# A change to a kernel

A Trainium2 kernel in raw Bass. Each change is traced through the code before it is run; then its result is given, and at the end why.

## The inputs

From the reference program:

~~~python
D_MODEL = 1024
BATCH = 1
SEQ = 256
DEPTH = 2
N_MIXERS = 2
N_RWKV_LAYERS = (DEPTH + 1) // 2
N_DSA_LAYERS = DEPTH // 2
N_META = 16
D_FF = 2816
NORM_EPS = 1e-6
HEAD_DIM = 64
ROPE_DIM = HEAD_DIM // 4
ROPE_THETA = 500000.0
RWKV_HEADS = D_MODEL // HEAD_DIM
D_DECAY_LORA = 64
D_AAA_LORA = 64
D_GATE_LORA = 160
RWKV_LN_EPS = 64e-5
ATT_HEADS = D_MODEL // HEAD_DIM
ATT_KV_HEADS = 4
ATT_GROUP = ATT_HEADS // ATT_KV_HEADS
IDX_HEADS = 8
IDX_DIM = 64
TOPK_MAX = 256
Q_BLOCK = 128
ATT_Q_W = ATT_HEADS * HEAD_DIM
ATT_KV_W = ATT_KV_HEADS * HEAD_DIM
IDX_Q_W = IDX_HEADS * IDX_DIM
ATT_SPLITS = (ATT_Q_W, ATT_Q_W + ATT_KV_W, ATT_Q_W + 2 * ATT_KV_W,
              ATT_Q_W + 2 * ATT_KV_W + IDX_Q_W, ATT_Q_W + 2 * ATT_KV_W + IDX_Q_W + IDX_DIM)
ATT_IN_W = ATT_Q_W + 2 * ATT_KV_W + IDX_Q_W + IDX_DIM + IDX_HEADS
DEPTH_2 = 1
HEAD_DIM_A = 64
N_HEADS_A = 8
WIDTH_A = N_HEADS_A * HEAD_DIM_A
DILATED_BRANCHES = ((128, 1), (512, 4), (2048, 16))
N_HEADS_B = 8
def setup_inputs(seed=0):
    out = dict(first_inputs(seed))
    for name, value in second_inputs(seed + 1).items():
        if name != "x":
            out[name + "_2"] = value
    return out
def setup_inputs(seed=0):
    import zlib
    import numpy as np
    out = dict(_drawn_inputs(seed))
    spreads = {}
    factors = {'rk_w1': 3.436,
     'rk_w2': 3.603,
     'rk_k_k': 3.227,
     'rk_lnx_g': 2.735,
     'at_q_g': 8.0,
     'at_k_g': 8.0,
     'norm_mix_g_2': 3.861,
     'qnorm_a_g_2': 8.0,
     'knorm_a_g_2': 7.873,
     'cq_norm_g_2': 8.0,
     'ckv_norm_g_2': 7.044,
     'qnorm_b_g_2': 8.0,
     'knorm_b_g_2': 8.0,
     'norm_ffn_g_2': 4.856}
    for name, (base, spread) in spreads.items():
        noise = np.random.default_rng([zlib.crc32(name.encode()), seed]).standard_normal(out[name].shape)
        drawn = base * np.exp(spread * noise) if base else spread * noise
        out[name] = __import__('jax').numpy.asarray(drawn.astype(out[name].dtype))
    for name, factor in factors.items():
        out[name] = (out[name] * factor).astype(out[name].dtype)
    return out
~~~

## The kernel

This version passes the check below. Parts that the changes do not touch are left out, as marked.

~~~python
import math
from contextlib import ExitStack, contextmanager
import numpy as np
import concourse.bass as bass
from concourse import mybir
F32 = mybir.dt.float32
F32R = mybir.dt.float32r
I32 = mybir.dt.int32
ALU = mybir.AluOpType
ACT = mybir.ActivationFunctionType
AX = mybir.AxisListType
D = 1024
KC = D // 128
META = 16
SEQ = 256
T = META + SEQ
# ... lines 17 to 25 left out
CH = 32
NCH = 9
NB = 3
TP = NB * BLK
# ... lines 30 to 46 left out
U0, G0, UN, GN, UW = {}, {}, {}, {}, {}
_u = _g = 0
for _name, _n, _m, _w in STAGES:
    U0[_name], G0[_name], UN[_name], GN[_name], UW[_name] = _u, _g, _n, _m, _w
# ... lines 51 to 58 left out
VEC = {}
# ... lines 60 to 64 left out
    VEC[_name] = _c
    _c += _n
NVEC = _c
# ... lines 68 to 138 left out
class Link:
    def __init__(self, eng, sem):
        self.eng, self.sem, self.n, self.i, self.per = eng, sem, 0, None, 0
    def value(self):
        return self.n if self.i is None else self.i * self.per + self.n
    def do(self, ins):
        ins.then_inc(self.sem, 1)
        self.n += 1
    def sync(self):
        self.eng.wait_ge(self.sem, self.value())
    def __call__(self, ins):
        self.do(ins)
        self.sync()
    @contextmanager
    def loop(self, times, per):
        first = self.n
        with self.eng.Fori(0, times) as i:
            self.i, self.per = i, per
            yield i
            assert self.n - first == per, f"steps {self.n - first}, not {per}"
        self.i = None
        self.n = first + per * times
# ... lines 161 to 175 left out
X0, XM0 = {}, {}
_x = _m = 0
for _name, _n in SPLITS:
    X0[_name], XM0[_name] = _x, _m
# ... lines 180 to 187 left out
def build(nc, t):
    ctx = ExitStack()
    with ctx:
# ... lines 191 to 200 left out
        def sem(name):
            return ctx.enter_context(nc.semaphore(name))
# ... lines 203 to 208 left out
        ident = keep("ident", [128, 128])
        ones = keep("ones", [128, 128])
        bo64 = keep("bo64", [128, 128])
        sel = keep("sel", [128, 88])
        vec = keep("vec", [128, NVEC])
        ss = keep("ss", [128, T])
        rstd = keep("rstd", [128, T])
# ... lines 216 to 218 left out
        xh, xl = [None, None], [None, None]
        xh[0] = xr("xh0", [128, KC, T], F32R)
        xl[0] = xr("xl0", [128, KC, T], F32R)
        after_x0 = xr.here
        xh[1] = xr("xh1", [128, KC, T], F32R)
        xl[1] = xr("xl1", [128, KC, T], F32R)
# ... lines 225 to 232 left out
        sq = ff("sq", [128, 2, 2, T])
        xg = ff("xg", [128, 2, 2, T])
# ... lines 235 to 255 left out
        R_ = rk("R_", [128, KC, TP])
# ... lines 257 to 276 left out
        L_ = QQ = [sc(f"L{e}", [96, TP]) for e in range(4)]
        LT = [sc(f"LT{e}", [96, TP]) for e in range(4)]
        xx_at = sc.here
        XX = [sc(f"XX{e}", [96, TP]) for e in range(4)]
# ... lines 281 to 311 left out
        b2 = Region(after_x1)
        qka = b2("qka", [128, 8, SEQ])
        vat = b2("vat", [128, 2, 512])
        craw = b2("craw", [128, 8, SEQ])
        krope = b2("krope", [128, SEQ])
        cxf_at = b2.here
        qkb = b2("qkb", [96, 16, SEQ])
        vbt = b2("vbt", [128, 2, 512])
        bias = b2("bias", [128, 8, 256])
# ... lines 321 to 326 stand in the diff
        ang = b2("ang", [128, SEQ])
        red = b2("red", [128, SEQ])
        freq = b2("freq", [128, 2])
        distt = b2("distt", [33, 384])
        relb = b2("relb", [33, 8, 128])
        bt = b2("bt", [128, 2, SEQ])
        cvr = b2("cvr", [128, 2, SEQ])
        csq = Region(cxf_at + 4 * 8 * SEQ)("csq", [128, 8, SEQ])
        cxf = Region(cxf_at)("cxf", [128, 8, SEQ])
        attn_at = max(ds_.here, b2.here)
        an = Region(attn_at)
        biasw = Region(attn_at)("biasw", [128, 8, 384])
# ... lines 339 to 350 left out
        PS = ctx.enter_context(nc.psum_tensor("PS", [128, 8, 512], F32))
# ... lines 352 to 358 left out
        s_unit = sem("unit_used")
        s_free = sem("group_drained")
        s_xm = sem("x_made")
        s_xh = sem("x_high")
        s_x = sem("x_low")
        s_sq = sem("squared")
        s_ssa = sem("squares_added")
        s_nmm = sem("norm_summed")
        s_var = sem("mean_square")
        s_std = sem("root")
        s_gate = sem("gate_scaled")
        s_sig = sem("gate_sigmoid")
# ... lines 371 to 376 stand in the diff
        s_const = sem("constants_arrived")
        s_rkc = sem("scan_masks_arrived")
        s_dsc = sem("dsa_tables_arrived")
        s_bc = sem("last_block_tables_arrived")
        s_tanh, s_ghs = sem("tanh_done"), sem("gate_lora_sigmoid")
        s_lhd, s_lhh, s_lhl = sem("lora_drained"), sem("lora_high"), sem("lora_low")
        s_ghd, s_ghh, s_ghl = sem("gate_lora_drained"), sem("gate_lora_high"), sem("gate_lora_low")
        s_part = sem("part_of_unit")
# ... lines 385 to 393 left out
        s_gm, s_gr = sem("gram_product"), sem("gram_masked")
# ... lines 395 to 411 left out
        s_csq, s_css, s_cnm, s_cv, s_cst = (sem("latent_squared"), sem("latent_squares_added"),
                                            sem("latent_summed"), sem("latent_var"), sem("latent_root"))
        s_ang, s_sin = sem("angles"), sem("sines")
        s_bwm, s_bw, s_bst, s_bld = (sem("bias_rows_product"), sem("bias_rows"), sem("bias_stored"),
# ... lines 416 to 419 left out
        after = {"f0": None, "f1": "f2", "f2": None, "f3": None}
        gain = {"f0": norm_col(0, 0), "f1": norm_col(0, 2), "f2": norm_col(1, 0), "f3": norm_col(1, 2)}
# ... lines 422 to 424 left out
        def bank(G):
            return 2 * (G % 2)
        def mask(k):
            return masks[0:BLK, k, :].unsqueeze(1).broadcast_to([BLK, NB, BLK])
        def blocks(x):
            return x.rearrange("p (b t) -> p b t", b=NB)
        block = ctx.enter_context(nc.Block())
        @block.sync
# ... lines 433 to 441 stand in the diff
                    for u in us:
                        U = u0 + u
                        arrived, split = val(16 * (U // RAW), i, 16), val(2 * (U - RAW + 1), i, 8)
                        s = src[u] if i is None else src[bass.ds(i * 4 + u, 1)].rearrange("o p w -> (o p) w")
                        if i is not None:
                            sp.reg_mov(r_arrived, arrived)
                            sp.reg_mov(r_split, split)
                            arrived, split = r_arrived, r_split
                        if name == "rk_o" and u == 3:
                            sp.wait_ge(s_yc, KC)
                        if U >= RAW:
                            sp.wait_ge(s_raw[U % RAW], arrived)
                            sp.wait_ge(s_lo, split)
                        sp.dma_start(raw[U % RAW][:, 0:w], s).then_inc(s_raw[U % RAW], 16)
                turns(link, UN[name], 4, 0, body, RAW - u0 if u0 < RAW else 0)
            for name, *_ in STAGES:
                load(name)
            sp.wait_ge(s_free, G0["b_ff2"] + 8)
            sp.dma_start(t["out"], outt[:, :, :]).then_inc(s_out, 16)
            sp.wait_ge(s_out, 16)
        @block.gpsimd
# ... lines 463 to 468 stand in the diff
                pool.wait_ge(s_bon, KC)
                for q in range(4):
                    for pp in range(2):
                        if q and pp == 0:
                            pool.wait_ge(s_yvm, 2 * q)
                        for n, (dst, src) in enumerate(((bh[pp], B_), (kh[pp], K_))):
                            ins = tt(dst[:, :].rearrange("p (n t) -> p n t", t=CH),
                                     src[:, 2 * q + pp, :].rearrange("p (n t) -> p n t", t=CH),
# ... lines 477 to 483 stand in the diff
                            pool.wait_ge(s_q, 16 * q + 4 * (lv - 1) + e + 1)
                            tt(blocks(LM[e][:, :]), blocks(LT[e][:, :]), mask(5 + lv), ALU.mult).then_inc(s_lm, 1)
            for name, n, _m, w in STAGES:
                u0 = U0[name]
                def body(us, i):
                    for u in us:
                        U = u0 + u
                        for q, part in enumerate(halves(w)):
                            pool.wait_ge(s_hi, val(2 * U + q + 1, i, 8))
                            if U >= SPL:
                                pool.wait_ge(s_unit, val(2 * (U - SPL) + q + 1, i, 8))
# ... lines 495 to 567 left out
        def _(pe):
            link = Link(pe, None)
            mm = nc.tensor.matmul
# ... lines 571 to 578 left out
            def norm_sum(name, n):
                pe.wait_ge(s_ssa, 8 * (N0[name] + 1))
                mm(PS[:, 6, 0:n], ones[:, :], ss[:, 0:n], start=True, stop=True).then_inc(s_nmm, 1)
            def project(name, n, b, x, norm=None, straight=0):
                def body(us, i):
                    for u in us:
                        U, G = U0[name] + u, G0[name] + u
                        for mi in range(2):
# ... lines 587 to 589 left out
                            for k in range(KC):
                                if x and u == 0 and mi == 0:
                                    pe.wait_ge(s_x, X0[x] + k + 1)
# ... lines 593 to 595 left out
                            last.then_inc(s_unit, 1)
# ... lines 597 to 604 left out
            def project_down(name, n, hh, hl, stride, nk, ready):
                half = nk // 2
                def body(ms, i):
                    for m in ms:
                        G = G0[name] + m
                        for part in range(2):
# ... lines 611 to 613 left out
                            for k in range(half):
# ... lines 615 to 622 left out
                                if k in (7, half - 1):
                                    last.then_inc(s_unit, 1)
# ... lines 625 to 871 left out
            for c in range(KC):
# ... lines 873 to 876 left out
                mm(PS[:, 4 + c % 2, 0:T], bo64[:, :], K_[:, c, 0:T], start=True, stop=True).then_inc(s_mum, 1)
# ... lines 878 to 893 left out
            for g in range(4):
# ... lines 895 to 901 left out
                last.then_inc(*((s_part, 1) if g < 3 else (s_unit, 2)))
# ... lines 903 to 914 left out
            last.then_inc(s_rcm, 1)
# ... lines 916 to 925 left out
            last.then_inc(s_unit, 2)
# ... lines 927 to 935 left out
            for b in range(2):
                nk = META + 128 * (b + 1)
                for hd in range(8):
# ... lines 939 to 942 left out
                    mm(PS[:, 2 + n % 2, 0:nk], rawq[r, 12 + hd // 2, META + 128 * b:META + 128 * b + 128],
# ... lines 944 to 948 left out
            swiglu("f3")
            project("b_qa", SEQ, 0, "b", norm="b")
            project("b_ka", SEQ, 0, "b")
            pe.wait_ge(s_free, G0["b_qa"] + 1)
            for j in range(2):
# ... lines 954 to 959 stand in the diff
                pe.wait_ge(s_free, G - 1)
                for j in range(2):
                    for k in range(KC):
                        last = products(PS[:, bank(G) + j, 0:256], weights(U, ALLR, slice(k * 256, k * 256 + 256)),
                                        (xh[0][:, k, j * 128:j * 128 + 128], xl[0][:, k, j * 128:j * 128 + 128]),
                                        k == 0, k == KC - 1, tokens=True)
                last.then_inc(s_unit, 2)
            project("b_cq", SEQ, 0, "b")
            project("b_ckv", SEQ, 0, "b")
            U, G = U0["b_tail"], G0["b_tail"]
            pe.wait_ge(s_lo, 2 * U + 2)
            pe.wait_ge(s_free, G - 1)
            for k in range(KC):
# ... lines 973 to 986 stand in the diff
                pe.wait_ge(s_free, G - 1)
                for mi in range(2):
                    for k in range(6):
                        if u == 0:
                            pe.wait_ge(s_x, X0["cq"] + k + 1)
                        c = k * 192 + mi * 96
# ... lines 993 to 998 stand in the diff
            for g in range(3):
                G = G0["b_ukv"] + g
                pe.wait_ge(s_free, G - 1)
                for mi in range(2):
                    for k in range(2):
                        if g < 2:
                            c = k * 1024 + (2 * g + mi) * 128
                            last = products(PS[:, bank(G) + mi, 0:SEQ], weights(U, ALLR, slice(c, c + 128)),
                                            (xh[1][:, 6 + k, 0:SEQ], xl[1][:, 6 + k, 0:SEQ]), k == 0, k == 1)
                        else:
                            c = k * 1024 + 512
                            tb = slice(mi * 128, mi * 128 + 128)
                            last = products(PS[:, bank(G) + mi, 0:512], weights(U, ALLR, slice(c, c + 512)),
                                            (xh[1][:, 6 + k, tb], xl[1][:, 6 + k, tb]), k == 0, k == 1, tokens=True)
                last.then_inc(*((s_part, 1) if g < 2 else (s_unit, 2)))
            pe.wait_ge(s_free, G0["b_ukv"] + 3)
# ... lines 1015 to 1029 left out
        def _(dve):
            v = nc.vector
            step = Link(dve, s_dve)
            def col(c, rows=slice(0, 128)):
                return vec[rows, c:c + 1]
            def low(dst, src, high, signal):
                v.tensor_tensor(dst, src, high.bitcast(F32), ALU.subtract).then_inc(signal, 1)
            def rms(name, n):
                dve.wait_ge(s_nmm, N0[name] + 1)
                v.tensor_scalar(rstd[:, 0:n], PS[:, 6, 0:n], 1 / D, EPS, ALU.mult, ALU.add).then_inc(s_var, 1)
# ... lines 1040 to 1043 left out
            def add_squares(name, tile, src, n, i=None, per=2):
                v.tensor_tensor(ss[:, 0:n], ss[:, 0:n], src, ALU.add).then_inc(s_ssa, 1)
                dve.wait_ge(s_ssa, val(8 * N0[name] + tile + 1, i, per))
            def swiglu(f):
                n, name, hb = tok[f], f + "_in", HB[f]
                def first(u, i):
                    U, G = U0[name] + u, G0[name] + u
                    dve.wait_ge(s_unit, val(2 * U + 1, i, 8))
                    v.tensor_tensor(gate[:, u % 2, 0:n], PS[:, bank(G), 0:n], rstd[:, 0:n], ALU.mult).then_inc(s_gate, 1)
                    dve.wait_ge(s_unit, val(2 * U + 2, i, 8))
                    v.tensor_tensor(upg[:, u % 2, 0:n], PS[:, bank(G) + 1, 0:n], rstd[:, 0:n], ALU.mult).then_inc(s_free, 1)
# ... lines 1055 to 1079 left out
            def residual(name, n, w, units, factor, norm, g, split):
                groups, per = 8 // w, 4 if w == 2 else 2
                def add(j, i):
                    U, G = U0[name] + units * (j + 1) - 1, G0[name] + j
                    dve.wait_ge(s_unit, val(2 * (U + 1), i, 2 * per * units))
# ... lines 1085 to 1093 left out
                    for q in range(w):
                        m = j * w + q
                        if i is None:
                            v.tensor_scalar(xg[:, j % 2, q, 0:n], hv(n, m)[:, 0, :], col(g + m), None, ALU.mult).then_inc(s_xm, 1)
                        else:
                            v.tensor_scalar(xg[:, j % 2, q, 0:n], h[:, bass.ds(i * per + m, 1), T - n:T].rearrange("p o n -> p (o n)"),
                                            vec[:, bass.ds(i * per + (g + m), 1)], None, ALU.mult).then_inc(s_xm, 1)
                def after_act(j, i):
                    dve.wait_ge(s_sq, val(Q0[norm] + j + 1, i, per))
# ... lines 1103 to 1106 left out
                    for q in range(w):
                        m = j * w + q
                        dve.wait_ge(s_xh, val(X0[split] + m + 1, i, per))
# ... lines 1110 to 1120 left out
            def split_input(name, b, made, n, chunks=range(KC), at0=0):
                for k in chunks:
                    dve.wait_ge(s_xh, X0[name] + k - at0 + 1)
                    low(xl[b][:, k, 0:n], made(k), xh[b][:, k, 0:n], s_x)
            def head_norms(which):
# ... lines 1126 to 1132 left out
                for g in groups(which):
                    n, o = tiles[g[0]]["n"], hinv[g[3] % 2]
                    dve.wait_ge(s_hroot, g[3] + 1)
                    v.reciprocal(o[0:g[2], 0:n], o[0:g[2], 0:n]).then_inc(s_hi_, 1)
# ... lines 1137 to 1156 left out
            def attention(which):
                jobs, j0 = JOBS[which]
                for j in range(len(jobs) + 4):
# ... lines 1160 to 1165 left out
                        step(v.tensor_tensor_reduce(lg[:, c % 2, 0:nk], PS[:, j % 2, 0:nk], x["add"], x["scale"],
                                                    NEG * 100, ALU.add, ALU.max, amx[:, c:c + 1]))
# ... lines 1168 to 1177 left out
                    if 0 <= j - 4 < len(jobs):
                        x, c = jobs[j - 4], j0 + j - 4
                        r = slice(64 * (x["head"] % 2), 64 * (x["head"] % 2) + 64)
                        o = slice(128 * x["b"], 128 * x["b"] + 128)
                        dve.wait_ge(s_oh, c + 1)
                        low(xl[1][r, x["head"] // 2, o], PS[r, 4 + c % 2, 0:128], xh[1][r, x["head"] // 2, o], s_ol)
            def drain2(name, u, dst, rows=slice(0, 128), n=T):
                U, G = U0[name] + u, G0[name] + u
                dve.wait_ge(s_unit, 2 * (U + 1))
                v.tensor_copy(dst, PS[rows, bank(G):bank(G) + 2, 0:n]).then_inc(s_free, 1)
            def drain_normed(name, u, dst, n):
                U, G = U0[name] + u, G0[name] + u
                dve.wait_ge(s_unit, 2 * (U + 1))
                v.tensor_tensor(dst, PS[:, bank(G):bank(G) + 2, 0:n],
                                rstd[:, 0:n].unsqueeze(1).broadcast_to([128, 2, n]), ALU.mult).then_inc(s_free, 1)
# ... lines 1193 to 1209 stand in the diff
            rms("rk", T)
            for c in range(KC):
                step.do(v.scalar_tensor_tensor(hn[:, c, :], h[:, c, :], col(norm_col(0, 1) + c), rstd[:, :],
                                               ALU.mult, ALU.mult))
            step.sync()
            step.do(v.tensor_tensor(xx[:, :, 1:T], hn[:, :, 0:T - 1], hn[:, :, 1:T], ALU.subtract))
            step(v.tensor_scalar(xx[:, :, 0:1], hn[:, :, 0:1], -1.0, None, ALU.mult))
            def mix(s, which):
                if s:
                    dve.wait_ge(s_x, X0[f"m{s}"])
                for c in range(KC):
                    v.scalar_tensor_tensor(xmf[:, c, :], xx[:, c, :], col(VEC["rk_mix"] + 8 * which + c), hn[:, c, :],
                                           ALU.mult, ALU.add).then_inc(s_xm, 1)
                if s >= 2:
                    dve.wait_ge(s_unit, 2 * U0[("rk_k", "rk_v", "lora_wa", "lora_g")[s - 2]])
# ... lines 1225 to 1230 left out
            for u in range(4):
                drain2("rk_r", u, R_[:, 2 * u:2 * u + 2, 0:T])
            mix(2, 3)
            for u in range(4):
                drain2("rk_k", u, K_[:, 2 * u:2 * u + 2, 0:T])
            mix(3, 1)
            for u in range(4):
                drain2("rk_v", u, V_[:, 2 * u:2 * u + 2, 0:T])
            mix(4, 4)
            U, G = U0["lora_wa"], G0["lora_wa"]
            dve.wait_ge(s_unit, 2 * (U + 1))
            v.tensor_copy(lh[0:64, :], PS[0:64, bank(G), 0:T]).then_inc(s_lhd, 1)
            v.tensor_copy(lh[64:128, :], PS[64:128, bank(G) + 1, 0:T]).then_inc(s_free, 1)
# ... lines 1244 to 1247 left out
            dve.wait_ge(s_unit, 2 * (U + 1))
            v.tensor_copy(gh[:, :, :], PS[0:80, bank(G):bank(G) + 2, 0:T]).then_inc(s_free, 1)
# ... lines 1250 to 1254 left out
            for m in range(KC):
# ... lines 1256 to 1258 left out
                else:
                    dve.wait_ge(s_unit, 2 * (U0["wa2"] + 1))
                v.tensor_scalar(W_[:, m, 0:T], PS[:, bank(G), 0:T], col(VEC["w0"] + m), None, ALU.add).then_inc(s_wa, 1)
                v.tensor_scalar(a_g[:, m, :], PS[:, bank(G) + 1, 0:T], col(VEC["a0"] + m), None, ALU.add).then_inc(s_free, 1)
            for c in range(KC):
                v.tensor_scalar(A_[:, c, 0:T], K_[:, c, 0:T], col(VEC["k_k"] + c), None, ALU.mult).then_inc(s_kk, 1)
# ... lines 1265 to 1269 left out
            v.reciprocal(kden[:, :], kden[:, :]).then_inc(s_kki, 1)
# ... lines 1271 to 1297 left out
            for half in range(2):
                for q in (2 * half, 2 * half + 1):
                    c0 = 2 * q
                    for pp in range(2):
                        for n, dst in enumerate((ktok[pp], vtok[pp])):
                            dve.wait_ge(s_tr, 4 * (c0 + pp) + 3 + n)
                            v.tensor_copy(dst[:, :, :], PS[0:BLK, 4 * pp + 2 + n, 0:384].rearrange("p (b f) -> p b f", b=NB)
                                          ).then_inc(s_tkd, 1)
                    for n in range(20):
                        e, ty = n // 5, n % 5
                        dst = (LT[e][:, :], L_[e][:, :], lak[e][:, :], mrb[:, 4 * (q % 2) + e, :], mrk[e][:, :])[ty]
                        dve.wait_ge(s_gm, 20 * q + n + 1)
                        v.tensor_tensor(blocks(dst), blocks(PS[0:BLK, n % 8, 0:TP]), mask((0, 1, 0, 2, 2)[ty]),
# ... lines 1311 to 1319 stand in the diff
                            dve.wait_ge(s_xt, 16 * q + 4 * lv + e + 1)
                            if lv < 3:
                                step.do(v.tensor_tensor(XX[e][:, :], XX[e][:, :], PS[0:BLK, 4 + e, 0:TP], ALU.add))
                            v.tensor_tensor(XT[e][:, :], XT[e][:, :], PS[0:BLK, e, 0:TP], ALU.add).then_inc(s_xd, 1)
                    for pp in range(2):
# ... lines 1325 to 1331 left out
                q4 = slice(4 * half, 4 * half + 4)
# ... lines 1333 to 1372 left out
            v.reciprocal(kden[:, :], kden[:, :]).then_inc(s_gni, 1)
            for m in range(4):
                dve.wait_ge(s_gnb, m + 1)
                for n in range(2):
                    c = 2 * m + n
                    ins = v.scalar_tensor_tensor(R_[:, c, 0:T], R_[:, c, 0:T], col(VEC["lnx_g"] + c),
                                                 PS[:, 4 + 2 * (m % 2) + n, 0:T], ALU.mult, ALU.mult)
                    if n:
                        ins.then_inc(s_gnd, 1)
# ... lines 1382 to 1386 left out
            for g in range(4):
# ... lines 1388 to 1390 left out
                else:
                    dve.wait_ge(s_unit, 2 * (U0["g2"] + 1))
# ... lines 1393 to 1402 left out
            for name, c0 in (("at_q", 0), ("at_k", 8), ("at_qi", 12), ("at_tail", 16)):
                for u in range(UN[name]):
                    drain_normed(name, u, rawq[:, c0 + 2 * u:c0 + 2 * u + 2, :], T)
            dve.wait_ge(s_rcm, 1)
            step(v.tensor_copy(rcol_a[0:BLK, :, :], PS[0:BLK, 6, 0:12].rearrange("p (j c) -> p j c", c=4)))
            U, G = U0["at_v"], G0["at_v"]
            dve.wait_ge(s_unit, 2 * (U + 1))
            for j in range(NB):
                kn = min(BLK, T - BLK * j)
                ins = v.tensor_scalar(vt[0:kn, j, :], PS[0:kn, bank(G) + j // 2, (j % 2) * 256:(j % 2) * 256 + 256],
                                      rcol_a[0:kn, j, 0:1], None, ALU.mult)
                ins.then_inc(s_free if j == 2 else s_dve, 1)
# ... lines 1415 to 1422 left out
            for b in range(2):
                nk = META + 128 * (b + 1)
                for hd in range(8):
                    n = b * 8 + hd
                    dve.wait_ge(s_rl, n + 1)
                    if hd == 0:
                        ins = v.tensor_scalar(score[:, b, 0:nk], rel[:, n % 2, 0:nk], wit[:, b, 0:1], None, ALU.mult)
                    else:
                        ins = v.scalar_tensor_tensor(score[:, b, 0:nk], rel[:, n % 2, 0:nk], wit[:, b, hd:hd + 1],
                                                     score[:, b, 0:nk], ALU.mult, ALU.add)
                    ins.then_inc(s_ra, 1)
                    dve.wait_ge(s_ra, n + 1)
            for b in range(2):
                nk = META + 128 * (b + 1)
                step(v.tensor_tensor(taken[0][:, b, 0:nk], score[:, b, 0:nk], cap[:, b, 0:nk], ALU.min))
                for rnd in range(TOPK // 8):
                    src, dst = taken[rnd % 2][:, b, 0:nk], taken[(rnd + 1) % 2][:, b, 0:nk]
# ... lines 1440 to 1450 left out
            for u in range(2):
                drain_normed("b_qa", u, qka[:, 2 * u:2 * u + 2, :], SEQ)
            dve.wait_ge(s_bc, 96)
            step(v.tensor_copy(posf[:, :], posi[:, :]))
            step(v.tensor_scalar(ang[:, :], posf[:, :], freq[:, 0:1], None, ALU.mult))
            for n, (turn, shift) in enumerate(((0.25, math.pi / 2), (0.0, 0.0))):
# ... lines 1457 to 1459 left out
                step(v.scalar_tensor_tensor(red[:, :], posf[:, :], -C1, ang[:, :], ALU.mult, ALU.add))
                for part in (C2, C3):
                    step(v.scalar_tensor_tensor(red[:, :], posf[:, :], -part, red[:, :], ALU.mult, ALU.add))
                step(v.tensor_scalar(red[:, :], red[:, :], shift, PI, ALU.add, ALU.min))
# ... lines 1464 to 1469 stand in the diff
                U, G = U0["b_va"] + u, G0["b_va"] + u
                dve.wait_ge(s_unit, 2 * (U + 1))
                for j in range(2):
                    ins = v.tensor_scalar(vat[:, j, u * 256:u * 256 + 256], PS[:, bank(G) + j, 0:256],
# ... lines 1474 to 1492 stand in the diff
                    ins = v.tensor_copy(bt[:, n, :], csq[:, k, :])
                else:
# ... lines 1495 to 1523 stand in the diff
            dve.wait_ge(s_bld, 128)
            attention("b")
            dve.wait_ge(s_ol, 64)
            residual("b_o", SEQ, 2, 1, 1.0, "ff", VEC["norm_ffn"], "ff")
            def ff1(us, i):
                us = list(us)
                def tail(u):
                    dve.wait_ge(s_hf2, val(u + 1, i, 4))
                    o = slice(2 * u * SEQ, 2 * u * SEQ + 2 * SEQ) if i is None else bass.ds(i * (8 * SEQ) + 2 * u * SEQ, 2 * SEQ)
                    low(hid2_l[:, o], hidf2[:, u % 2, :, :].rearrange("p m n -> p (m n)"), hid2_h[:, o], s_hlo2)
                for k, u in enumerate(us):
                    U, G = U0["b_ff1"] + u, G0["b_ff1"] + u
                    dve.wait_ge(s_unit, val(2 * (U + 1), i, 8))
# ... lines 1537 to 1547 left out
            for m in range(KC):
                U, G = U0["b_ff2"] + 2 * m + 1, G0["b_ff2"] + m
                dve.wait_ge(s_unit, 2 * (U + 1))
                v.tensor_tensor(outt[:, m, :], PS[:, bank(G), 0:SEQ], hv(SEQ, m)[:, 0, :], ALU.add).then_inc(s_free, 1)
        @block.scalar
        def _(act):
# ... lines 1554 to 1556 left out
            def f(out, in_, func, **kw):
                return a.activation(out, in_, func, **kw)
            def hi(U, i=None, k=4, w=None):
                if U >= UNITS:
                    return
                w = widths[U] if w is None else w
                act.wait_ge(s_raw[U % RAW], val(16 * (U // RAW + 1), i, 4 * k))
                for q, part in enumerate(halves(w)):
                    if U >= SPL:
                        act.wait_ge(s_unit, val(2 * (U - SPL) + q + 1, i, 2 * k))
                    f(whi[U % SPL][:, part], raw[U % RAW][:, part], ACT.Copy).then_inc(s_hi, 1)
            def ahead(name, norm=None, n=T):
                for u in range(UN[name]):
                    hi(U0[name] + u + 1)
                    if u == 0 and norm:
                        root(norm, n)
            def last_width(name, u):
                return max(UW[name], widths[U0[name] + UN[name]])
            def root(name, n):
                act.wait_ge(s_var, N0[name] + 1)
                f(rstd[:, 0:n], rstd[:, 0:n], ACT.Sqrt).then_inc(s_std, 1)
            def swiglu_in(fn):
                n, name, hb = tok[fn], fn + "_in", HB[fn]
                def high(u, i):
                    act.wait_ge(s_hid, val(hb + u + 1, i, 4))
                    o = slice(u * T, u * T + n) if i is None else bass.ds(i * (4 * T) + u * T, n)
                    f(hid_h[:, o], hidf[:, u % 2, 0:n], ACT.Copy).then_inc(s_hhi, 1)
# ... lines 1584 to 1596 left out
            def residual(name, n, w, units, norm, split):
                per = 4 if w == 2 else 2
                def after_add(j, i):
                    act.wait_ge(s_free, val(G0[name] + j + 1, i, per))
                    x = hv(n, j * w, j * w + w) if i is None else h[:, bass.ds(i * per + j, 1), T - n:T]
                    f(sq[:, j % 2, 0:w, 0:n], x, ACT.Square).then_inc(s_sq, 1)
                    for q in range(w if split else 0):
                        m = j * w + q
                        act.wait_ge(s_xm, val(XM0[split] + m + 1, i, per))
                        o = slice(m, m + 1) if i is None else bass.ds(i * per + m, 1)
                        f(xh[0][:, o, 0:n].rearrange("p o n -> p (o n)"), xg[:, j % 2, q, 0:n], ACT.Copy).then_inc(s_xh, 1)
# ... lines 1608 to 1620 left out
            def split_input(name, b, made, n, chunks=range(KC)):
                for k in chunks:
                    act.wait_ge(s_xm, XM0[name] + k + 1)
                    f(xh[b][:, k, 0:n], made(k), ACT.Copy).then_inc(s_xh, 1)
# ... lines 1625 to 1637 left out
            def attention(which):
                jobs, j0 = JOBS[which]
                for j in range(len(jobs) + 4):
# ... lines 1641 to 1648 left out
                    if 0 <= j - 2 < len(jobs):
# ... lines 1650 to 1654 left out
                        if which == "at":
                            short = x["v"][-1][2]
                            f(pts[0:BLK, c % 2, 0:nv - 1, :], PS[0:BLK, 2 + c % 2, 0:(nv - 1) * 128].rearrange(
                                "p (n q) -> p n q", q=128), ACT.Copy).then_inc(s_act, 1)
                            step.n += 1
                            f(pts[0:short, c % 2, nv - 1, :], PS[0:short, 2 + c % 2, (nv - 1) * 128:nv * 128],
                              ACT.Copy).then_inc(s_pte, 1)
                        else:
                            f(pts[:, c % 2, 0:nv, :], PS[:, 2 + c % 2, 0:nv * 128].rearrange("p (n q) -> p n q", q=128),
                              ACT.Copy).then_inc(s_pte, 1)
                    if 0 <= j - 3 < len(jobs):
                        x, c = jobs[j - 3], j0 + j - 3
                        r = slice(64 * (x["head"] % 2), 64 * (x["head"] % 2) + 64)
# ... lines 1668 to 1682 stand in the diff
            def mixed(s):
                if s >= 2:
                    act.wait_ge(s_unit, 2 * U0[("rk_k", "rk_v", "lora_wa", "lora_g")[s - 2]])
                split_input(f"m{s}", s % 2, lambda k: xmf[:, k, :], T)
            mixed(0)
            mixed(1)
            ahead("rk_r")
            mixed(2)
            ahead("rk_k")
            mixed(3)
            ahead("rk_v")
# ... lines 1694 to 1698 left out
            f(lh_h[:, :], lh[:, :], ACT.Copy).then_inc(s_lhh, 1)
# ... lines 1700 to 1703 left out
            f(gh_h[:, :, :], gh[:, :, :], ACT.Copy).then_inc(s_ghh, 1)
# ... lines 1705 to 1716 left out
            for q in range(4):
                c0 = 2 * q
                for pp in range(2):
                    p = 2 * (q % 2) + pp
                    for n, dst in enumerate((atok[pp][:, :, :], btok[:, :, p * 128:p * 128 + 128])):
                        act.wait_ge(s_tr, 4 * (c0 + pp) + n + 1)
                        f(dst, PS[0:BLK, 4 * pp + n, 0:384].rearrange("p (b f) -> p b f", b=NB), ACT.Copy).then_inc(s_tka, 1)
                for lv in range(4):
                    for e in range(4):
                        act.wait_ge(s_q, 16 * q + 4 * lv + e + 1)
                        f(QQ[e][:, :], PS[0:BLK, e, 0:TP], ACT.Copy).then_inc(s_qc, 1)
                for pp in range(2):
                    act.wait_ge(s_p1, c0 + pp + 1)
                    f(p1[pp][:, :, :], PS[0:BLK, pp, 0:384].rearrange("p (b f) -> p b f", b=NB), ACT.Copy).then_inc(s_p1c, 1)
                for pp in range(2):
                    act.wait_ge(s_ztm, c0 + pp + 1)
                    f(A_[:, c0 + pp, :], PS[:, 2 + pp, 0:TP], ACT.Copy).then_inc(s_zt, 1)
                for pp in range(2):
                    p = 2 * (q % 2) + pp
                    act.wait_ge(s_gvm, c0 + pp + 1)
                    f(GV[:, :, p * 64:p * 64 + 64].rearrange("q (b j) i -> q j b i", j=3),
                      PS[:, 3 * pp:3 * pp + 3, 0:192].rearrange("q j (b i) -> q j b i", i=64),
                      ACT.Copy).then_inc(s_gv, 1)
# ... lines 1740 to 1745 left out
            for k in range(KC):
                act.wait_ge(s_free, G0["g2"] + k // 2 + 1)
                f(xh[1][:, k, :], V_[:, k, 0:T], ACT.Copy).then_inc(s_xh, 1)
# ... lines 1749 to 1753 left out
            for dst, name in ((rot_a[:, :], "rot_a"), (cs_a[:, :, :], "cs_a"), (cap[:, :, :], "cap")):
                src = t[name] if name == "rot_a" else t[name].rearrange("p (c n) -> p c n", c=2)
                act.dma_start(dst, src).then_inc(s_dsc, 16)
# ... lines 1757 to 1771 left out
            for dst, name in ((causal, "causal"), (rot_b, "rot_b"), (freq, "freq"), (distt, "dist")):
                act.dma_start(dst[:, :], t[name]).then_inc(s_bc, 16)
            act.dma_start(relb[:, :, :], t["relb"]).then_inc(s_bc, 16)
            act.dma_start(posi[:, :], t["pos"].broadcast_to([128, SEQ])).then_inc(s_bc, 16)
            ahead("b_qa", "b", SEQ)
            ahead("b_ka")
# ... lines 1778 to 1798 stand in the diff
            for hd in range(8):
                act.dma_start(bias[:, hd, :], skewed[:, hd * 384:hd * 384 + 256]).then_inc(s_bld, 16)
            act.wait_ge(s_free, G0["b_ukv"] + 3)
            head_norms("b")
            attention("b")
            residual("b_o", SEQ, 2, 1, "ff", "ff")
            def ff1(us, i):
                for u in us:
                    hi(U0["b_ff1"] + u + 1, i, 4, 2048)
# ... lines 1808 to 1880 left out
def kernel(**inputs):
# ... lines 1882 to 1889 left out
    t["rows"] = nc.dram_tensor("bias_rows_scratch", [128 * 8 * 384], F32, kind="Internal").ap()
# ... lines 1891 to 1894 left out
~~~

## The check

Each version is built for the chip and then run in the instruction-level simulator with its race detector on. The run must end, and the outputs must be finite and agree with the reference within bounds. A version can fail by a data race, a semaphore race, a deadlock, NaN or inf, wrong values, a read of memory that it has not written, or a refusal by the build. The simulator fills memory that was never written with NaN and refuses most reads of bytes that still belong to an earlier tile.

## Change 1, to the kernel above

~~~diff
--- before.py
+++ after.py
@@ -321,6 +321,7 @@
         causal = b2("causal", [128, 256])
         rot_b = b2("rot_b", [128, 96])
         cs_b = b2("cs_b", [128, 2, SEQ])
+        rcol_c = b2("rcol_c", [128, 2, 4])
         rcol_b = b2("rcol_b", [128, 2, 4])
         posi = b2("posi", [128, SEQ], I32)
         posf = b2("posf", [128, SEQ])
@@ -371,6 +372,7 @@
         s_hid = sem("hidden_made")
         s_hhi = sem("hidden_high")
         s_hlo = sem("hidden_low")
+        s_cinv = sem("latent_inverse")
         s_rcm = sem("token_rms_in_rows")
         s_dve, s_act, s_pool = sem("dve_step"), sem("act_step"), sem("pool_step")
         s_h0 = sem("h_arrived")
@@ -433,9 +435,6 @@
         def _(sp):
             link = Link(sp, None)
             r_arrived, r_split = sp.alloc_register("arrived"), sp.alloc_register("split")
-            sp.dma_start(h[:, :, :], t["h0"]).then_inc(s_h0, 16)
-            for dst, name in ((ident, "ident"), (ones, "ones"), (bo64, "bo64"), (sel, "sel"), (vec, "vec")):
-                sp.dma_start(dst[:, :], t[name]).then_inc(s_const, 16)
             def load(name):
                 src, w, u0 = t["w_" + name], UW[name], U0[name]
                 def body(us, i):
@@ -463,6 +462,7 @@
         def _(pool):
             link = Link(pool, None)
             def scan_part():
+                step = Link(pool, s_pool)
                 tt = nc.gpsimd.tensor_tensor
                 pool.wait_ge(s_lo, 2 * (U0["g2"] + 1))
                 pool.wait_ge(s_rkc, 16)
@@ -477,7 +477,9 @@
                                      wend[:, 2 * q + pp, :].unsqueeze(2).broadcast_to([128, NCH, CH]), ALU.mult)
                             ins.then_inc(s_bk, 1)
                     for e in range(4):
-                        pool.wait_ge(s_gr, 20 * q + 5 * e + 1)
+                        pool.wait_ge(s_gr, 20 * q + 5 * e + 2)
+                        step(tt(blocks(XX[e][:, :]), blocks(L_[e][:, :]), mask(3), ALU.mult))
+                        step.do(tt(blocks(XX[e][:, :]), blocks(XX[e][:, :]), mask(9), ALU.add))
                         tt(blocks(LM[e][:, :]), blocks(LT[e][:, :]), mask(5), ALU.mult).then_inc(s_lm, 1)
                     for lv in range(1, 4):
                         for e in range(4):
@@ -954,6 +956,11 @@
                 last = mm(PS[:, 6, 4 * j:4 * j + 4], rstd[:, j * 128:j * 128 + 128], ident[:, 0:4],
                           start=True, stop=True)
             last.then_inc(s_rcm, 1)
+            pe.wait_ge(s_bc, 96)
+            for hd in range(8):
+                if hd >= 2:
+                    pe.wait_ge(s_bw, hd - 1)
+                mm(PS[:, 4 + hd % 2, 0:384], relb[:, hd, :], distt[:, :], start=True, stop=True).then_inc(s_bwm, 1)
             for u in range(2):
                 U, G = U0["b_va"] + u, G0["b_va"] + u
                 pe.wait_ge(s_lo, 2 * U + 2)
@@ -973,14 +980,10 @@
                 last = products(PS[:, bank(G), 0:SEQ], weights(U, ALLR, slice(k * 128, k * 128 + 128)),
                                 (xh[0][:, k, 0:SEQ], xl[0][:, k, 0:SEQ]), k == 0, k == KC - 1)
             last.then_inc(s_unit, 2)
-            pe.wait_ge(s_bc, 96)
-            for hd in range(8):
-                if hd >= 2:
-                    pe.wait_ge(s_bw, hd - 1)
-                mm(PS[:, 4 + hd % 2, 0:384], relb[:, hd, :], distt[:, :], start=True, stop=True).then_inc(s_bwm, 1)
-            for n, need in enumerate((6, 8)):
-                pe.wait_ge(s_css, need)
+            def latent_sum(n):
+                pe.wait_ge(s_css, (6, 8)[n])
                 mm(PS[:, 6 + n, 0:SEQ], ones[:, :], bt[:, n, :], start=True, stop=True).then_inc(s_cnm, 1)
+            latent_sum(0)
             for u in range(4):
                 U, G = U0["b_uq"] + u, G0["b_uq"] + u
                 pe.wait_ge(s_lo, 2 * U + 2)
@@ -993,6 +996,13 @@
                         last = products(PS[0:96, bank(G) + mi, 0:SEQ], weights(U, ALLR, slice(c, c + 96)),
                                         (xh[1][:, k, 0:SEQ], xl[1][:, k, 0:SEQ]), k == 0, k == 5)
                 last.then_inc(s_unit, 2)
+                if u == 0:
+                    latent_sum(1)
+            pe.wait_ge(s_cinv, 2)
+            for j in range(2):
+                last = mm(PS[:, 6, 4 * j:4 * j + 4], cvr[:, 1, j * 128:j * 128 + 128], ident[:, 0:4],
+                          start=True, stop=True)
+            last.then_inc(s_rcm, 1)
             U = U0["b_ukv"]
             pe.wait_ge(s_lo, 2 * U + 2)
             pe.wait_ge(s_x, X0["ckv"] + 2)
@@ -1193,17 +1203,18 @@
             step(v.memset(epsc[:, :], 0.0))
             start_sum()
             dve.wait_ge(s_const, 80)
-            dve.wait_ge(s_h0, 16)
-            for j in range(4):
-                for q in range(2):
-                    m = 2 * j + q
-                    if j >= 2:
-                        dve.wait_ge(s_xh, m - 3)
-                    v.tensor_scalar(xg[:, j % 2, q, :], h[:, m, :], col(gain["f0"] + m), None, ALU.mult).then_inc(s_xm, 1)
-                    dve.wait_ge(s_sq, m + 1)
-                    add_squares("f0", m, sq[:, m % 2, 0, :], T)
-                    dve.wait_ge(s_xh, m + 1)
-                    low(xl[0][:, m, :], xg[:, j % 2, q, :], xh[0][:, m, :], s_x)
+            for m in range(KC + 1):
+                if m in (0, 4):
+                    dve.wait_ge(s_h0, 4 * m + 16)
+                if m < KC:
+                    if m >= 4:
+                        dve.wait_ge(s_x, m - 3)
+                    v.tensor_scalar(xg[:, (m // 2) % 2, m % 2, :], h[:, m, :], col(gain["f0"] + m), None, ALU.mult).then_inc(s_xm, 1)
+                if m:
+                    dve.wait_ge(s_sq, m)
+                    add_squares("f0", m - 1, sq[:, (m - 1) % 2, 0, :], T)
+                    dve.wait_ge(s_xh, m)
+                    low(xl[0][:, m - 1, :], xg[:, ((m - 1) // 2) % 2, (m - 1) % 2, :], xh[0][:, m - 1, :], s_x)
             swiglu("f0")
             residual("f0_dn", T, 1, 2, 0.5, "rk", None, None)
             dve.wait_ge(s_ssa, 8 * N0["rk"] + 8)
@@ -1311,9 +1322,7 @@
                                         ALU.mult).then_inc(s_gr, 1)
                         if ty == 1:
                             dve.wait_ge(s_gr, 20 * q + n + 1)
-                            step.do(v.tensor_tensor(blocks(XX[e][:, :]), blocks(L_[e][:, :]), mask(3), ALU.mult))
                             step(v.tensor_tensor(blocks(XT[e][:, :]), blocks(LT[e][:, :]), mask(4), ALU.mult))
-                            step.do(v.tensor_tensor(blocks(XX[e][:, :]), blocks(XX[e][:, :]), mask(9), ALU.add))
                             v.tensor_tensor(blocks(XT[e][:, :]), blocks(XT[e][:, :]), mask(9), ALU.add).then_inc(s_xi, 1)
                     for lv in range(4):
                         for e in range(4):
@@ -1464,6 +1473,9 @@
                 v.tensor_scalar(cs_b[:, n, :], red[:, :], -PI, None, ALU.max).then_inc(s_ang, 1)
             for u in range(2):
                 drain_normed("b_ka", u, qka[:, 4 + 2 * u:6 + 2 * u, :], SEQ)
+            for hd in range(8):
+                dve.wait_ge(s_bwm, hd + 1)
+                v.tensor_copy(biasw[:, hd, :], PS[:, 4 + hd % 2, 0:384]).then_inc(s_bw, 1)
             dve.wait_ge(s_rcm, 2)
             step(v.tensor_copy(rcol_b[:, :, :], PS[:, 6, 0:8].rearrange("p (j c) -> p j c", c=4)))
             for u in range(2):
@@ -1474,19 +1486,10 @@
                                           rcol_b[:, j, 0:1], None, ALU.mult)
                     ins.then_inc(s_free if j else s_dve, 1)
                 step.n += 1
-            for u in range(3):
-                drain_normed("b_cq", u, craw[:, 2 * u:2 * u + 2, :], SEQ)
-            drain_normed("b_ckv", 0, craw[:, 6:8, :], SEQ)
-            U, G = U0["b_tail"], G0["b_tail"]
-            dve.wait_ge(s_unit, 2 * (U + 1))
-            v.tensor_tensor(krope[64:96, :], PS[64:96, bank(G), 0:SEQ], rstd[64:96, 0:SEQ], ALU.mult).then_inc(s_free, 1)
-            dve.wait_ge(s_free, G + 1)
-            for hd in range(8):
-                dve.wait_ge(s_bwm, hd + 1)
-                v.tensor_copy(biasw[:, hd, :], PS[:, 4 + hd % 2, 0:384]).then_inc(s_bw, 1)
-            dve.wait_ge(s_sin, 2)
-            step(v.tensor_scalar(cs_b[:, 1, :], cs_b[:, 1, :], freq[:, 1:2], None, ALU.mult))
-            for k in range(8):
+            def latent_in(k):
+                g = VEC["cq_g"] + k if k < 6 else VEC["ckv_g"] + k - 6
+                v.tensor_scalar(cxf[:, k, :], craw[:, k, :], col(g), None, ALU.mult).then_inc(s_xm, 1)
+            def latent_add(k):
                 dve.wait_ge(s_csq, k + 1)
                 n = 0 if k < 6 else 1
                 if k in (0, 6):
@@ -1495,29 +1498,62 @@
                     ins = v.tensor_tensor(bt[:, n, :], bt[:, n, :], csq[:, k, :], ALU.add)
                 ins.then_inc(s_css, 1)
                 dve.wait_ge(s_css, k + 1)
-            for n, width in enumerate((768, 256)):
+            def latent_low(k):
+                dve.wait_ge(s_xh, X0["cq"] + k + 1)
+                low(xl[1][:, k, 0:SEQ], cxf[:, k, :], xh[1][:, k, 0:SEQ], s_x)
+            def latent_root(n, width):
                 dve.wait_ge(s_cnm, n + 1)
                 v.tensor_scalar(cvr[:, n, :], PS[:, 6 + n, 0:SEQ], 1 / width, EPS, ALU.mult, ALU.add).then_inc(s_cv, 1)
-            dve.wait_ge(s_cst, 2)
-            step(v.reciprocal(cvr[:, :, :], cvr[:, :, :]))
-            for k in range(8):
-                g = VEC["cq_g"] + k if k < 6 else VEC["ckv_g"] + k - 6
-                v.scalar_tensor_tensor(cxf[:, k, :], craw[:, k, :], col(g), cvr[:, 0 if k < 6 else 1, :],
-                                       ALU.mult, ALU.mult).then_inc(s_xm, 1)
-            split_input("cq", 1, lambda k: cxf[:, k, :], SEQ, range(8))
+                dve.wait_ge(s_cst, n + 1)
+                v.reciprocal(cvr[:, n, :], cvr[:, n, :]).then_inc(s_cinv, 1)
+                dve.wait_ge(s_cinv, n + 1)
             for u in range(4):
-                drain2("b_uq", u, qkb[:, 2 * u:2 * u + 2, :], slice(0, 96), SEQ)
+                name, w = ("b_cq", u) if u < 3 else ("b_ckv", 0)
+                drain_normed(name, w, craw[:, 2 * u:2 * u + 2, :], SEQ)
+                dve.wait_ge(s_free, G0["b_cq"] + u + 1)
+                latent_in(2 * u)
+                latent_in(2 * u + 1)
+                if u:
+                    for k in (2 * u - 2, 2 * u - 1):
+                        latent_low(k)
+                        latent_add(k)
+            latent_low(6)
+            latent_low(7)
+            U, G = U0["b_tail"], G0["b_tail"]
+            dve.wait_ge(s_unit, 2 * (U + 1))
+            v.tensor_tensor(krope[64:96, :], PS[64:96, bank(G), 0:SEQ], rstd[64:96, 0:SEQ], ALU.mult).then_inc(s_free, 1)
+            latent_add(6)
+            latent_add(7)
+            dve.wait_ge(s_sin, 2)
+            step(v.tensor_scalar(cs_b[:, 1, :], cs_b[:, 1, :], freq[:, 1:2], None, ALU.mult))
+            latent_root(0, 768)
+            for u in range(4):
+                U, G = U0["b_uq"] + u, G0["b_uq"] + u
+                dve.wait_ge(s_unit, 2 * (U + 1))
+                v.tensor_tensor(qkb[:, 2 * u:2 * u + 2, :], PS[0:96, bank(G):bank(G) + 2, 0:SEQ],
+                                cvr[0:96, 0:1, :].broadcast_to([96, 2, SEQ]), ALU.mult).then_inc(s_free, 1)
+                if u == 0:
+                    latent_root(1, 256)
             for hd in range(8):
                 step.do(v.tensor_copy(qkb[64:96, 8 + hd, :], krope[64:96, :]))
+            dve.wait_ge(s_rcm, 3)
+            step(v.tensor_copy(rcol_c[:, :, :], PS[:, 6, 0:8].rearrange("p (j c) -> p j c", c=4)))
             for g in range(2):
                 G = G0["b_ukv"] + g
                 dve.wait_ge(s_part, 10 + g + 1)
                 pair = qkb[0:64, 8 + 4 * g:12 + 4 * g, :].rearrange("p (a e) t -> p a e t", e=2)
-                step.do(v.tensor_copy(pair[:, :, 0, :], PS[0:64, bank(G):bank(G) + 2, 0:SEQ]))
-                v.tensor_copy(pair[:, :, 1, :], PS[64:128, bank(G):bank(G) + 2, 0:SEQ]).then_inc(s_free, 1)
+                for e in range(2):
+                    r = slice(64 * e, 64 * e + 64)
+                    ins = v.tensor_tensor(pair[:, :, e, :], PS[r, bank(G):bank(G) + 2, 0:SEQ],
+                                          cvr[r, 1:2, :].broadcast_to([64, 2, SEQ]), ALU.mult)
+                    ins.then_inc(s_free if e else s_dve, 1)
+                step.n += 1
             U, G = U0["b_ukv"], G0["b_ukv"] + 2
             dve.wait_ge(s_unit, 2 * (U + 1))
-            v.tensor_copy(vbt[:, :, :], PS[:, bank(G):bank(G) + 2, 0:512]).then_inc(s_free, 1)
+            for j in range(2):
+                ins = v.tensor_scalar(vbt[:, j, :], PS[:, bank(G) + j, 0:512], rcol_c[:, j, 0:1], None, ALU.mult)
+                ins.then_inc(s_free if j else s_dve, 1)
+            step.n += 1
             dve.wait_ge(s_free, G + 1)
             head_norms("b")
             dve.wait_ge(s_hsc, NT0["b"] + 12)
@@ -1668,15 +1704,23 @@
                         act.wait_ge(s_om, c + 1)
                         f(xh[1][r, x["head"] // 2, 128 * x["b"]:128 * x["b"] + 128], PS[r, 4 + c % 2, 0:128],
                           ACT.Copy).then_inc(s_oh, 1)
+            for m in (0, 4):
+                act.dma_start(h[:, m:m + 4, :], t["h0"][:, m:m + 4, :]).then_inc(s_h0, 16)
+                if m == 0:
+                    act.dma_start(vec[:, :], t["vec"]).then_inc(s_const, 16)
+            for dst, name in ((ones, "ones"), (ident, "ident"), (bo64, "bo64"), (sel, "sel")):
+                act.dma_start(dst[:, :], t[name]).then_inc(s_const, 16)
             act.dma_start(masks[:, :, :], t["scan"].rearrange("p (k s) -> p k s", s=BLK)).then_inc(s_rkc, 16)
-            hi(0)
-            act.wait_ge(s_h0, 16)
             for m in range(KC):
+                if m in (0, 4):
+                    act.wait_ge(s_h0, 4 * m + 16)
                 if m >= 2:
                     act.wait_ge(s_ssa, m - 1)
                 f(sq[:, m % 2, 0, :], h[:, m, :], ACT.Square).then_inc(s_sq, 1)
                 act.wait_ge(s_xm, m + 1)
                 f(xh[0][:, m, :], xg[:, (m // 2) % 2, m % 2, :], ACT.Copy).then_inc(s_xh, 1)
+                if m == 2:
+                    hi(0)
             swiglu_in("f0")
             residual("f0_dn", T, 1, 2, "rk", None)
             root("rk", T)
@@ -1778,21 +1822,29 @@
             for n in range(2):
                 act.wait_ge(s_ang, n + 1)
                 f(cs_b[:, n, :], cs_b[:, n, :], ACT.Sin).then_inc(s_sin, 1)
-            for name in ("b_va", "b_cq", "b_ckv", "b_tail"):
-                ahead(name)
-            for k in range(8):
-                if k == 0:
-                    act.wait_ge(s_free, G0["b_tail"] + 1)
+            ahead("b_va")
+            def latent(k):
+                if k % 2 == 0:
+                    act.wait_ge(s_free, G0["b_cq"] + k // 2 + 1)
                 f(csq[:, k, :], craw[:, k, :], ACT.Square).then_inc(s_csq, 1)
+                act.wait_ge(s_xm, XM0["cq"] + k + 1)
+                f(xh[1][:, k, 0:SEQ], cxf[:, k, :], ACT.Copy).then_inc(s_xh, 1)
+            for u, U in enumerate((U0["b_cq"] + 1, U0["b_cq"] + 2, U0["b_ckv"], U0["b_tail"], U0["b_uq"])):
+                hi(U)
+                if u:
+                    latent(2 * u - 2)
+                    latent(2 * u - 1)
             for n in range(2):
                 act.wait_ge(s_cv, n + 1)
                 f(cvr[:, n, :], cvr[:, n, :], ACT.Sqrt).then_inc(s_cst, 1)
-            split_input("cq", 1, lambda k: cxf[:, k, :], SEQ, range(8))
+                if n == 0:
+                    hi(U0["b_uq"] + 1)
             act.wait_ge(s_bw, 8)
             act.dma_start(t["rows"].rearrange("(p w) -> p w", p=128), biasw[:, :, :].rearrange("p h x -> p (h x)")
                           ).then_inc(s_bst, 16)
-            for name in ("b_uq", "b_ukv"):
-                ahead(name)
+            for u in range(1, 4):
+                hi(U0["b_uq"] + u + 1)
+            ahead("b_ukv")
             act.wait_ge(s_bst, 16)
             pitch = 8 * 384 - 1
             skewed = t["rows"][127:127 + 128 * pitch].rearrange("(p w) -> p w", w=pitch)
~~~

### Trace

1. Hunks in order.
 - `rcol_c` [128,2,4] fp32 added in `b2`, 32 bytes per partition.
 - Semaphore `s_cinv` added.
 - SP loses the loads of `h` and the five constants.
 - Pool gets a `step` on `s_pool`, waits `s_gr` one higher, and makes `XX[e]` from `L_[e]` with masks 3 and 9.
 - PE moves the bias-row products (banks 4, 5) ahead of `b_va`. It splits the latent sums (banks 6, 7) around `b_uq` unit 0 and adds a third `s_rcm` product in bank 6.
 - DVE skews the opening loop, drops its `XX` work, moves the `biasw` copies, pipelines the latent chunks, and applies `cvr` in the drains of `b_uq` and `b_ukv`.
 - ACT issues `h` in two DMAs on `s_h0`, then the constants, and interleaves `latent(k)` with `hi`.

2. Opening constants. The `s_const` loads are `vec`, `ones`, `ident`, `bo64`, `sel`: 5 x 16 = 80, and DVE waits for 80. The total can be met only when all five have landed. Closed.

3. Opening `h`. ACT issues `h[:, 0:4, :]` with `.then_inc(s_h0, 16)`, then `vec` on `s_const`, then `h[:, 4:8, :]` with `.then_inc(s_h0, 16)`. No wait stands between the issues. Both consumers wait `s_h0 >= 4 * m + 16`, so 16 at m=0 and 32 at m=4. Does 16 prove that the first half is in? The maximum is 32, with both DMAs in flight. The Trainium skill, in the DMA page's account of why a DMA counts 16, says that engines finish independently and that two DMAs in flight sharing a semaphore can meet the first threshold with increments of the second. Being on one issuing queue does not give completion order. With 15 increments from the first half and one from the second, 16 is reached while one share of `h[:, 0:4]` is missing. ACT then runs `f(sq[:, m % 2, 0, :], h[:, m, :], ACT.Square)` at m=0.

4. Is there another fence before that read? ACT goes from the mask DMA issue straight into the loop; `s_const` is not waited there. DVE waits `s_const >= 80`, but that wait is DVE's and does not hold ACT before its read of `h`. Before the change one DMA brought all of `h` with 16, so the wait was unambiguous. The 32 wait is sound; the 16 wait is not. This suspicion stays open as a fault.

5. Opening loop slots. Trip m=0 writes `xg[:,0,0]`; trip 1 writes `xg[:,0,1]`, then adds square 0 and makes low 0. Trip 4 writes the slot of chunk 0 after `s_x >= 1`, which follows low 0 and, through `s_xh`, ACT's copy. Trip 8 only handles chunk 7. ACT at m=2 waits `s_ssa >= 1`, given in DVE trip 1. No cycle, no overwrite.

6. Pool and `XX`. `ty` 1 is `L_`, n = 5e+1, so `s_gr >= 20q + 5e + 2` is its completion: q=0,e=0 gives 2; q=3,e=3 gives 77. The first product is waited for by `step`; the add is followed by the `LM` product that raises `s_lm`. For a Pool core the same partitions are handled in sequence, so completion of `LM` on all cores follows the add. For the old `XX`, DVE's new gram results follow its `s_xt` waits on the previous round. The exact PE wait on `s_lm` before it reads `XX` is in left-out lines, as is any other use of `s_pool`; no fault is shown.

7. Bias rows. Six `s_bc` loads give 96. Product hd=2 reuses bank 4 after `s_bw >= 1`; hd=7 waits for 6. DVE reaches those copies after draining `b_ka`, whose units PE has already issued. PE then goes on to `b_va`. No deadlock. The `biasw` store still waits for `s_bw >= 8`.

8. Latent pipeline. DVE u=0 drains craw 0,1, waits `s_free`, and makes cxf 0,1. At u=1 it makes 2,3, then waits for `s_xh` of 0, which ACT gives in `latent(0)` after `hi(U0["b_cq"] + 2)`. At u=3, chunks 4,5 are finished; 6,7 follow. ACT conversions run cq1, cq2, ckv, tail, uq0, then uq1 between the roots, then uq2, uq3, ukv: none lost. The exact `SPL` value is not printed; with two slots each `hi` waits for a unit that PE can reach.

9. Latent overlays. `cxf` covers 8 x 256 x 4 = 8192 bytes and `csq` the next 8192, together `qkb`. Unit 0 of `b_uq` overwrites cxf 0,1 after DVE's lows and ACT's copies. `krope` copies overwrite `csq` after both sums' adds. Is the removed wait after the `krope` write missed? PE's wait `s_free >= G - 1` for `b_uq` u=1 covers the tail drain, and DVE waits for that unit before copying `krope`. Closed.

10. Roots and scales. `latent_sum(0)` needs 6 adds. DVE root 0 waits for ACT's Sqrt and its own reciprocal before `b_uq` is drained. PE runs unit 0, then sum 1; DVE drains unit 0, then root 1, which lets ACT's second Sqrt run. PE reads `cvr[:,1]` after `s_cinv >= 2`, which also follows DVE's bank 6 read. Multiplication by `ident[:, 0:4]` puts token p's factor in row p, column 0, so `rcol_c[:, j, 0:1]` scales value tokens correctly. A per-token scale commutes with the projection.

11. Legality and counts. The `b_ukv` drain takes one PSUM and one SBUF input on the same start partition, 0 or 64. Each pair raises `s_dve` once and `s_free` once, with `step.n += 1` per g; `vbt` does likewise. `s_rcm` waits are 1, 2, 3 and match three groups. Closed.

12. Weighing. The late pipeline holds where it is printed. The first fault met is the opening one: the wait for 16 on `s_h0` can be met by increments of either half's DMA. It exists in the ordering on every build, while stale data on a given run is only possible. The forecast is a semaphore race reported at the first use of `h`; the residual chance is that the check treats the two transfers as ordered.

Verdict before the run: it fails with a semaphore race (chance of passing: 22 in 100).

### Result

The version failed with a semaphore race.

~~~text
SemaphoreRace: Activation (I-15407) waits for semaphore $126 h_arrived >= 16, which can be met by Activation (I-15398) (incremented it to 16) and also by Activation (I-15400) (incremented it to 32): on hardware the wait may pass after either.
~~~

## Trying a fix

Step 3 found this fault: `h_arrived >= 16` can be met by I-15398, the first half's DMA, or by I-15400, the second's, whose total is 32. Each half needs its own semaphore, waited for at 16 by both DVE and ACT, which keeps both transfers in flight.

~~~diff
--- before.py
+++ after.py
@@ -377,4 +377,5 @@
         s_dve, s_act, s_pool = sem("dve_step"), sem("act_step"), sem("pool_step")
         s_h0 = sem("h_arrived")
+        s_h1 = sem("h_rest_arrived")
         s_const = sem("constants_arrived")
         s_rkc = sem("scan_masks_arrived")
@@ -1206,5 +1207,5 @@
             for m in range(KC + 1):
                 if m in (0, 4):
-                    dve.wait_ge(s_h0, 4 * m + 16)
+                    dve.wait_ge(s_h1 if m else s_h0, 16)
                 if m < KC:
                     if m >= 4:
@@ -1706,5 +1707,5 @@
                           ACT.Copy).then_inc(s_oh, 1)
             for m in (0, 4):
-                act.dma_start(h[:, m:m + 4, :], t["h0"][:, m:m + 4, :]).then_inc(s_h0, 16)
+                act.dma_start(h[:, m:m + 4, :], t["h0"][:, m:m + 4, :]).then_inc(s_h1 if m else s_h0, 16)
                 if m == 0:
                     act.dma_start(vec[:, :], t["vec"]).then_inc(s_const, 16)
@@ -1714,5 +1715,5 @@
             for m in range(KC):
                 if m in (0, 4):
-                    act.wait_ge(s_h0, 4 * m + 16)
+                    act.wait_ge(s_h1 if m else s_h0, 16)
                 if m >= 2:
                     act.wait_ge(s_ssa, m - 1)
~~~

Each semaphore now receives 16 from one DMA only, so a wait for 16 proves that its half has landed; `s_const` is waited for at its full 80. One semaphore is added, and the message's number 126 suggests room below 256. The main risk is a second fault hidden by the first, in the `XX` work moved to Pool or in the latent pipeline, where parts of the waits are left out. Chance of passing: 82 in 100.

The patched version passed the check.

The run confirms that with `s_h1` for the second half the race report is gone and no other fault shows; the patched version was not run on a chip. The patch cures the fault: each semaphore has one DMA behind its wait for 16. It adds no wait and gives up no overlap, for both halves are still issued without a wait between them. Its price is one more semaphore. The printed code shows no other place to mend.

## Why change 1 failed

The deciding rule is from the Trainium skill's DMA page, on why a DMA counts 16: the engines of a DMA finish independently, and when two DMAs in flight share a semaphore, the first threshold can be met with increments of the second. Before the change one DMA brought all of `h`, so 16 was the full total. A chip could be harmed: ACT's `Square` could read stale `h`. The skill page reports stale reads of this kind on trn2.

The trace in hindsight. The forecast of a semaphore race was right. Step 1 puts all the constants after both halves of `h`; `vec` is issued between the halves, as step 3 says. Step 3 decided it, and step 4 rightly found no other fence before ACT's read of `h[:, 0, :]`. Recounts hold: `s_const` 5 x 16 = 80, `s_bc` 6 x 16 = 96, Pool's last `s_gr` wait 60 + 15 + 2 = 77, `cxf` 8192 bytes.

Step 6 left PE's wait before reading `XX` open, in left-out lines, and step 8 assumed a value for `SPL`. The patched version keeps both parts and passes, so the check finds no fault there; that settles nothing about the chip.

To carry over. When one load is split into several DMAs issued without waits between them, check that no consumer waits for a partial total of a shared semaphore. By the Trainium skill, only the full total or one semaphore per transfer in flight shows which bytes have landed.
